# A change to a kernel

A Trainium2 kernel in raw Bass. Each change is traced through the code before it is run; then its result is given, and at the end why.

## The inputs

From the reference program:

~~~python
D_MODEL = 1024
BATCH = 1
SEQ = 512
DEPTH = 1
ATTN_HEADS = 8
ATTN_HEAD_DIM = 64
ATTN_WIDTH = ATTN_HEADS * ATTN_HEAD_DIM
HGRN_HEADS = 8
HGRN_HEAD_DIM = 64
HGRN_WIDTH = HGRN_HEADS * HGRN_HEAD_DIM
MIX_WIDTH = ATTN_WIDTH + HGRN_WIDTH
IN_SIZES = (ATTN_WIDTH, ATTN_WIDTH, ATTN_WIDTH, HGRN_WIDTH, HGRN_WIDTH, HGRN_WIDTH, HGRN_WIDTH)
IN_WIDTH = sum(IN_SIZES)
MOBA_BLOCK = 256
MOBA_TOPK = 3
Q_BLOCK = 64
HGRN_CHUNK = 64
N_BUCKETS = 32
MAX_DISTANCE = 128
N_GROUPS = 4
EXPERTS_PER_GROUP = 4
N_EXPERTS = N_GROUPS * EXPERTS_PER_GROUP
EXPERT_TOPK = 2
D_EXPERT = 512
LN_EPS = 1e-5
RMS_EPS = 1e-6
DEEPNORM_ALPHA = (2.0 * DEPTH) ** 0.25
DEEPNORM_BETA = (8.0 * DEPTH) ** -0.25
kernel_name = 'hybrid_moba_hgrn2_hiermoe_deepnorm'
_drawn_inputs = setup_inputs
def setup_inputs(seed: int = 0) -> dict:
    key = jax.random.key(seed)
    ks = jax.random.split(key, 20)
    f32 = jnp.float32
    nrm = lambda k, shape: jax.random.normal(k, shape, f32)
    beta = DEEPNORM_BETA
    col_scale = jnp.concatenate([jnp.full((s,), sc, f32) for s, sc in
                                 zip(IN_SIZES, (1.0, 1.0, beta, 1.0, 1.0, beta, 1.0))])
    return {
        'x': nrm(ks[0], (BATCH, SEQ, D_MODEL)),
        'w_in': nrm(ks[1], (DEPTH, D_MODEL, IN_WIDTH)) * D_MODEL ** -0.5 * col_scale,
        't5_bias': nrm(ks[2], (N_BUCKETS, ATTN_HEADS)) * 0.5,
        'hgrn_lb_logits': nrm(ks[3], (DEPTH + 1, HGRN_WIDTH)) * 0.5,
        'hgrn_norm_w': 1.0 + 0.01 * nrm(ks[4], (DEPTH, HGRN_WIDTH)),
        'w_o': nrm(ks[5], (DEPTH, MIX_WIDTH, D_MODEL)) * MIX_WIDTH ** -0.5 * beta,
        'ln1_g': 1.0 + 0.01 * nrm(ks[6], (DEPTH, D_MODEL)),
        'ln1_b': 0.01 * nrm(ks[7], (DEPTH, D_MODEL)),
        'w_group': nrm(ks[8], (DEPTH, D_MODEL, N_GROUPS)) * D_MODEL ** -0.5,
        'b_group': 0.01 * nrm(ks[9], (DEPTH, N_GROUPS)),
        'w_expert': nrm(ks[10], (DEPTH, N_GROUPS, D_MODEL, EXPERTS_PER_GROUP)) * D_MODEL ** -0.5,
        'b_expert': 0.01 * nrm(ks[11], (DEPTH, N_GROUPS, EXPERTS_PER_GROUP)),
        'w_gate': nrm(ks[12], (DEPTH, N_EXPERTS, D_MODEL, D_EXPERT)) * D_MODEL ** -0.5,
        'w_up': nrm(ks[13], (DEPTH, N_EXPERTS, D_MODEL, D_EXPERT)) * D_MODEL ** -0.5,
        'w_down': nrm(ks[14], (DEPTH, N_EXPERTS, D_EXPERT, D_MODEL)) * D_EXPERT ** -0.5 * beta,
        'ln2_g': 1.0 + 0.01 * nrm(ks[15], (DEPTH, D_MODEL)),
        'ln2_b': 0.01 * nrm(ks[16], (DEPTH, D_MODEL)),
    }
def setup_inputs(seed=0):
    import zlib
    import numpy as np
    out = dict(_drawn_inputs(seed))
    spreads = {}
    factors = {'t5_bias': 3.17,
     'hgrn_lb_logits': 2.69,
     'hgrn_norm_w': 8.0,
     'ln1_g': 4.435,
     'ln1_b': 4.144,
     'b_group': 8.0,
     'b_expert': 8.0,
     'ln2_g': 5.722,
     'ln2_b': 5.715}
    for name, (base, spread) in spreads.items():
        noise = np.random.default_rng([zlib.crc32(name.encode()), seed]).standard_normal(out[name].shape)
        drawn = base * np.exp(spread * noise) if base else spread * noise
        out[name] = jnp.asarray(drawn.astype(out[name].dtype))
    for name, factor in factors.items():
        out[name] = (out[name] * factor).astype(out[name].dtype)
    return out
~~~

## The kernel

This version passes the check below. Parts that the changes do not touch are left out, as marked.

~~~python
import math
from contextlib import ExitStack
import numpy as np
import concourse.bass as bass
from concourse import mybir
F32 = mybir.dt.float32
F32R = mybir.dt.float32r
I32 = mybir.dt.int32
U32 = mybir.dt.uint32
ALU = mybir.AluOpType
ACT = mybir.ActivationFunctionType
AX = mybir.AxisListType
P = 128
SEQ, D, WIDTH, HEADS, DH = 512, 1024, 512, 8, 64
T = SEQ // P
KD = D // P
PAIRS = HEADS // 2
CH = 64
NCH = SEQ // CH
N_BUCKETS, MAX_DISTANCE = 32, 128
NG, EPG, NE, DE = 4, 4, 16, 512
NL = NG + NE
LN_EPS, RMS_EPS = 1e-5, 1e-6
ALPHA = 2.0 ** 0.25
SCALE = DH ** -0.5
BIG = 1.0e30
STRIP = SEQ + P
F_FLOOR = 2.0 ** -63
CAP = 128
ROUNDS = SEQ // CAP - 1
OV_SLOTS = [0, 1, 2, 9, 10, 11]
PAD_PAIR = 4 * SEQ
UNIT = 2048
RING = 12
WBUF = 3
MIX_RING = 3
BLOCKS = [4, 3, 5, 6, 0, 2, 1]
WIN_UNITS = 2 * len(BLOCKS)
WO_UNITS = 4
MIX_UNITS = WIN_UNITS + WO_UNITS
LEVELS = [32, 16, 8, 4, 2, 1]
LEVEL_SLOTS = [7, 6, 8, 9, 7, 6]
GROUPS = 4 * (1 + len(LEVELS))
C_ID, C_TRI, C_ONE = 0, P, 2 * P
C_MASK = 3 * P
C_SCAN = C_MASK + 64 * (1 + len(LEVELS))
C_W4 = C_SCAN + SEQ
C_E16 = C_W4 + 4
C_PAIR = C_E16 + NE
C_PAD = C_PAIR + 4 * T
NC = C_PAD + 2 * NE
# ... lines 52 to 78 left out
def build(nc, t, out):
    with ExitStack() as ctx:
        def sb(name, shape, dt=F32):
            return ctx.enter_context(nc.sbuf_tensor(name, shape, dt))
        def sem(name):
            return ctx.enter_context(nc.semaphore(name))
        def sems(name, n):
            return [sem(f"{name}{i}") for i in range(n)]
        x1_dram = nc.dram_tensor("x1_dram", (SEQ, D), F32).ap()
        pair_dram = nc.dram_tensor("pair_dram", (2 * SEQ, D), F32).ap()
        slot_dram = nc.dram_tensor("slot_dram", (SEQ * NE, 2), I32).ap()
        strip_dram = nc.dram_tensor("strip_dram", (HEADS, STRIP), F32).ap()
# ... lines 91 to 95 left out
        misc = sb("misc", [P, 5120])
        cst = sb("cst", [P, NC])
# ... lines 98 to 109 left out
        def flat(slot):
            return ring[:, slot, :]
        x_tok = ring[:, 10:12, :].rearrange("p a (b d) -> p (a b) d", d=D)
        hq = flat(3).rearrange("p (a s) -> p a s", a=PAIRS)
        hk = flat(4).rearrange("p (a s) -> p a s", a=PAIRS)
        hb = flat(5).rearrange("p (a s) -> p a s", a=PAIRS)
        wlev = [flat(n).rearrange("p (a s) -> p a s", a=PAIRS) for n in LEVEL_SLOTS]
        qe = flat(8).rearrange("p (a s) -> p a s", a=PAIRS)
        logf = flat(9).rearrange("p (a s) -> p a s", a=PAIRS)
        ke_tok = flat(9).rearrange("p (i c) -> p i c", i=T)
        amat = flat(10).rearrange("p (g n) -> p g n", g=4)
        hv = flat(11).rearrange("p (i c) -> p i c", i=T)
        mix_r = flat(3).rearrange("p (i c) -> p i c", i=T)
        sq = flat(6)
        state = misc[:, 0:1024].rearrange("p (b a v) -> p b a v", b=2, a=PAIRS)
        gate = misc[:, 1024:3072].rearrange("p (i c) -> p i c", i=T)
        aq = flat(5).rearrange("p (a s) -> p a s", a=PAIRS)
        aq_hi, aq_lo = act_hi[:, 4:8, :], act_lo[:, 4:8, :]
        ak_hi, ak_lo = act_hi[:, 0:4, :], act_lo[:, 0:4, :]
        av = flat(7).rearrange("p (i c) -> p i c", i=T)
        strips = ring[:, 8:10, :].rearrange("p a (h n) -> p (a h) n", n=SEQ)
        mix_a = misc[:, 1024:3072].rearrange("p (i c) -> p i c", i=T)
        strip_sb = misc[0:HEADS, 3072:3072 + STRIP]
        x_res = ring[:, 9:11, :].rearrange("p a (b d) -> p (a b) d", d=D)
        lng = flat(11)[:, 0:D]
        lnb = flat(11)[:, D:2 * D]
        x1t = misc[:, 0:2048].rearrange("p (b k t) -> p b k t", b=2, k=KD)
        wr = misc[:, 2048:2048 + KD * NL].rearrange("p (k n) -> p k n", k=KD)
        rt = misc[:, 2304:5120]
        tab = misc[0:N_BUCKETS + 1, 4096:4104]
        hot = misc[0:N_BUCKETS + 1, 4104:4104 + STRIP]
        e_hi = act_hi[:, 0:4, :].rearrange("p (b k) t -> p b (k t)", b=2)
        e_lo = act_lo[:, 0:4, :].rearrange("p (b k) t -> p b (k t)", b=2)
        h_hi, h_lo = act_hi[:, 4, :], act_lo[:, 4, :]
        f_x1 = ring[:, 3:5, :].rearrange("p a (b d) -> p (a b) d", d=D)
        f_g, f_b = flat(5)[:, 0:D], flat(5)[:, D:2 * D]
        xg = misc[:, 0:2048].rearrange("p (b d) -> p b d", b=2)
        gs = misc[:, 2048:2560]
        hh = misc[:, 2560:3072]
        yb = misc[:, 3072:5120].rearrange("p (b d) -> p b d", b=2)
        NU = HEADS * T
        def unit(n):
            return 2 * (n // (2 * T)) + n % 2, (n // 2) % T
        def o_off(i):
            return P * (i * (i + 1) // 2)
        def p_buf(h, i):
            return flat(10 + h % 2)[:, o_off(i):o_off(i) + P * (i + 1)]
        def pt_buf(h, i):
            if h % 2 == 0:
                return flat(4)[:, o_off(i):o_off(i) + P * (i + 1)]
            if i < 3:
                return flat(10)[:, 1280 + o_off(i):1280 + o_off(i) + P * (i + 1)]
            return flat(4)[:, 1280:1280 + P * (i + 1)]
        def f_pair(i):
            return flat(6 + i)
# ... lines 165 to 185 left out
        def rcol(*shape):
            n = int(np.prod(shape))
            v = rt[:, T * NE + r_at[0]:T * NE + r_at[0] + n]
            r_at[0] += n
            names = "abcd"[:len(shape)]
            return v.rearrange("p (%s) -> p %s" % (" ".join(names), " ".join(names)), **dict(zip(names, shape)))
        r_msk = rt[:, 0:T * NE].rearrange("p (i e) -> p i e", i=T)
        r_l, r_m, r_g, r_gh, r_e, r_tmp = rcol(T, NL), rcol(T, 1), rcol(T, NG), rcol(T, NG), rcol(T, EPG), rcol(T, EPG)
        r_gsum, r_gw, r_top, r_top2 = rcol(T, 1), rcol(T, 1), rcol(T, 1), rcol(T, 1)
        r_h, r_sel, r_pos, r_t16, r_adr, r_cnt = rcol(2, T, EPG), rcol(2, T, NE), rcol(T, NE), rcol(T, NE), rcol(T, 2), rcol(1)
        r_ge, r_ee = r_g, r_e
        psum = ctx.enter_context(nc.psum_tensor("psum", [P, 8, 512], F32))
        s_ident, s_const, s_x, s_lb, s_small = sem("s_ident"), sem("s_const"), sem("s_x"), sem("s_lb"), sem("s_small")
        s_raw = sems("s_raw", RING)
        s_hi, s_lo, s_used = sem("s_hi"), sem("s_lo"), sem("s_used")
        s_xt, s_xthi, s_xtlo = sem("s_xt"), sem("s_xthi"), sem("s_xtlo")
        s_evac = sem("s_evac")
        s_dve, s_pool = sem("s_dve"), sem("s_pool")
        s_lbready, s_lnf, s_kk, s_scan = sem("s_lbready"), sem("s_lnf"), sem("s_kk"), sem("s_scan")
        s_eb, s_d, s_ed, s_qe, s_ke = sem("s_eb"), sem("s_d"), sem("s_ed"), sem("s_qe"), sem("s_ke")
        s_w, s_zero = sem("s_w"), sem("s_zero")
        s_ket, s_ketok, s_kv, s_state = sem("s_ket"), sem("s_ketok"), sem("s_kv"), sem("s_state")
        s_prod, s_copied, s_qkhi, s_qklo, s_av = sem("s_prod"), sem("s_copied"), sem("s_qkhi"), sem("s_qklo"), sem("s_av")
        s_sq, s_ms, s_sqrt, s_r, s_gate = sem("s_sq"), sem("s_ms"), sem("s_sqrt"), sem("s_r"), sem("s_gate")
        s_tab, s_strip, s_stripsb, s_stripd, s_strips = sem("s_tab"), sem("s_strip"), sem("s_stripsb"), sem("s_stripd"), sem("s_strips")
        s_score, s_logit, s_prob, s_pt, s_ptsb, s_pv, s_mixa = sem("s_score"), sem("s_logit"), sem("s_prob"), sem("s_pt"), sem("s_ptsb"), sem("s_pv"), sem("s_mixa")
        s_mixt, s_mixthi, s_mixtlo = sem("s_mixt"), sem("s_mixthi"), sem("s_mixtlo")
        s_wo, s_xres, s_ln, s_lnw, s_var, s_std, s_x1 = sem("s_wo"), sem("s_xres"), sem("s_ln"), sem("s_lnw"), sem("s_var"), sem("s_std"), sem("s_x1")
        s_x1out, s_x1t, s_x1tsb, s_logits, s_wr = sem("s_x1out"), sem("s_x1t"), sem("s_x1tsb"), sem("s_logits"), sem("s_wr")
        s_inter, s_mixr, s_flag = sem("s_inter"), sem("s_mixr"), sem("s_flag")
        s_cent, s_x1last, s_finlast, s_sel, s_lin, s_rexp, s_mask, s_pos, s_addr = sem("s_cent"), sem("s_x1last"), sem("s_finlast"), sem("s_sel"), sem("s_lin"), sem("s_rexp"), sem("s_mask"), sem("s_pos"), sem("s_addr")
        s_pads, s_slotw, s_slots = sem("s_pads"), sem("s_slotw"), sem("s_slots")
        s_out, s_eps, s_x1n, s_rneed, s_memz, s_half = sem("s_out"), sem("s_eps"), sem("s_x1n"), sem("s_rneed"), sem("s_memz"), sem("s_half")
        s_gidx, s_sidx, s_st1, s_st2, s_bn, s_lg, s_res = sem("s_gidx"), sem("s_sidx"), sem("s_st1"), sem("s_st2"), sem("s_bn"), sem("s_lg"), sem("s_res")
        s_fw, s_facc, s_fl, s_fn, s_fm = sem("s_fw"), sem("s_facc"), sem("s_fl"), sem("s_fn"), sem("s_fm")
        s_xg = sems("s_xg", 2)
# ... lines 222 to 232 left out
        wd = t["w_down"].rearrange("e (p c) d -> e p (c d)", p=P)
        def bank(b, n=512):
            return psum[:, b, 0:n]
        def banks(b, n):
            return psum[:, b:b + n, :].rearrange("p b n -> p (b n)")
        def turned(ap):
            return ap.rearrange("p (n q) -> p n q", q=P)[:, :, ::-1]
        block = ctx.enter_context(nc.Block())
        @block.sync
        def _(sp):
            def mixer_unit(u):
                if u >= MIX_RING:
                    sp.wait_ge(s_lo, u - MIX_RING + 1)
                dst = ring[:, u % MIX_RING, :]
                if u < WIN_UNITS:
                    k = 4 * (u % 2)
                    sp.dma_start(dst.rearrange("p (k n) -> p k n", k=4), w_in[:, k:k + 4, BLOCKS[u // 2], :]).then_inc(s_raw[u % MIX_RING], 16)
                else:
                    k = 2 * (u - WIN_UNITS)
                    sp.dma_start(dst.rearrange("p (k n) -> p k n", k=2), w_o[:, k:k + 2, :]).then_inc(s_raw[u % MIX_RING], 16)
            mixer_unit(0)
            sp.dma_start(ident, t["c_main"][:, C_ID:C_ID + P]).then_inc(s_ident, 16)
            sp.dma_start(x_tok, t["x"].rearrange("(i p) d -> p i d", p=P)).then_inc(s_x, 16)
            mixer_unit(1)
            sp.dma_start(cst[:, P:NC], t["c_main"][:, P:NC]).then_inc(s_const, 16)
            mixer_unit(2)
            with nc.allow_non_contiguous_dma(reason="a few small parameters"):
                sp.dma_start(lb2, t["hgrn_lb_logits"].rearrange("r (a p) -> p r a", p=P)).then_inc(s_lb, 16)
            sp.dma_start(tab[0:N_BUCKETS, :], t["t5_bias"]).then_inc(s_tab, 16)
            sp.dma_start(rbias[:, 0:NG], t["b_group"].broadcast_to((P, NG))).then_inc(s_small, 16)
            sp.dma_start(rbias[:, NG:NL], t["b_expert"].broadcast_to((P, NE))).then_inc(s_small, 16)
            sp.dma_start(hot, t["c_hot"]).then_inc(s_tab, 16)
            sp.dma_start(nw[:, :], t["hgrn_norm_w"].broadcast_to((P, WIDTH))).then_inc(s_small, 16)
            for u in range(3, 6):
                mixer_unit(u)
            sp.wait_ge(s_stripsb, 2)
            sp.dma_start(strip_dram, strip_sb).then_inc(s_stripd, 16)
            for u in range(6, 14):
                mixer_unit(u)
            sp.wait_ge(s_av, T)
            sp.wait_ge(s_stripd, 16)
            for h in range(HEADS):
                skew = bass.AP(tensor=strip_dram.tensor, offset=h * STRIP, ap=[[1, P], [1, SEQ]])
# ... lines 276 to 278 left out
            def expert_unit(m, e_g, e_d, slot):
                kind, half = m
                src, e = {"g": (wg, e_g), "u": (wu, e_g), "d": (wd, e_d)}[kind]
                sp.dma_start(ring[:, slot, :], src[bass.ds(e, 1), :, half * UNIT:(half + 1) * UNIT].rearrange("a p n -> (a p) n")).then_inc(s_raw[slot], 16)
            sp.wait_ge(s_mixtlo, KD)
            sp.dma_start(x_res, t["x"].rearrange("(i p) d -> p i d", p=P)).then_inc(s_xres, 16)
            sp.dma_start(lng, t["ln1_g"].broadcast_to((P, D))).then_inc(s_lnw, 16)
            sp.dma_start(lnb, t["ln1_b"].broadcast_to((P, D))).then_inc(s_lnw, 16)
            sp.dma_start(wr[:, :, 0:NG], t["w_group"].rearrange("(p k) g -> p k g", p=P)).then_inc(s_wr, 16)
            for g in range(NG):
# ... lines 289 to 324 left out
            sp.dma_start(f_x1, x1_dram.rearrange("(i p) d -> p i d", p=P)).then_inc(s_xo, 16)
            sp.dma_start(f_g, t["ln2_g"].broadcast_to((P, D))).then_inc(s_fw, 16)
            sp.dma_start(f_b, t["ln2_b"].broadcast_to((P, D))).then_inc(s_fw, 16)
            sp.wait_ge(s_flag, 2)
            over = sp.value_load(over_i[0:1, 0:1], min_val=0, max_val=1)
# ... lines 330 to 356 left out
        def _(pool):
# ... lines 358 to 360 left out
            pool.tensor_tensor(wlev[1].rearrange("p a (c s) -> p (a c) s", s=CH), b_ch,
                               b_ch[:, :, CH - 1:CH].broadcast_to((P, PAIRS * NCH, CH)), ALU.subtract).then_inc(s_d, 1)
            for l, m in enumerate(LEVELS):
                if l == 1:
                    pool.wait_ge(s_ket, T)
                elif l == 2:
                    pool.wait_ge(s_inter, NCH)
                elif l == 3:
                    pool.wait_ge(s_kv, NCH - 1)
                elif l >= 4:
                    pool.wait_ge(s_prod, 4 * (l - 4) + 8)
                src = hb.rearrange("p a (n s) -> p (a n) s", s=2 * m)
                pool.tensor_tensor(wlev[l].rearrange("p a (n s) -> p (a n) s", s=2 * m), src,
# ... lines 374 to 379 left out
            pool.wait_ge(s_const, 16)
            pool.tensor_copy(pad_i[:, :, :].rearrange("p e r -> p (e r)"), cst[:, C_PAD:C_PAD + 2 * NE]).then_inc(s_pool, 1)
            pool.tensor_copy(rec_i[:, :, :, :].rearrange("p i k r -> p (i k r)"), cst[:, C_PAIR:C_PAIR + 4 * T]).then_inc(s_pool, 1)
            pool.wait_ge(s_pool, 2)
            for r in range(SEQ // P):
# ... lines 385 to 399 left out
            def gather(e):
                if e >= 2:
                    pool.wait_ge(s_et, e - 1)
                pool.indirect_dma_start(out=xg[:, e % 2, :], out_offset=None, in_=x1_dram,
                                        in_offset=bass.IndirectOffsetOnAxis(ap=slots[:, e, 0:1].bitcast(U32), axis=0)).then_inc(s_xg[e % 2], 16)
            gather(0)
            gather(1)
# ... lines 407 to 416 left out
            with pool.If(over > 0):
                pool.sem_inc(s_ov["free"], 1)
                with pool.Fori(0, ROUNDS * NE) as i:
                    pool.wait_ge(s_ov["idx"], 16 * i + 16)
                    pool.sem_inc(s_ov["turn"], 1)
                    pool.indirect_dma_start(out=xg[:, 0, :], out_offset=None, in_=x1_dram,
                                            in_offset=bass.IndirectOffsetOnAxis(ap=ov_rec[:, 0:1].bitcast(U32), axis=0)).then_inc(s_ov["xg"], 16)
                    pool.wait_ge(s_ov["ysb"], i + 1)
                    pool.sem_inc(s_ov["turn"], 1)
# ... lines 426 to 433 left out
        def _(pe):
            def three(dst, lh, ll, rh, rl, first, last, done=None):
                pe.matmul(dst, lh, rh, start=first, stop=False, skip_group_check=True)
                pe.matmul(dst, lh, rl, start=False, stop=False, skip_group_check=True)
                return pe.matmul(dst, ll, rh, start=False, stop=last, skip_group_check=True)
# ... lines 439 to 444 left out
            def project(n):
                base = 4 * (n % 2)
                by_channel = BLOCKS[n] in (0, 1, 3, 4)
                for u in (2 * n, 2 * n + 1):
                    pe.wait_ge(s_lo, u + 1)
                    w = u % WBUF
                    for kk in range(4):
                        k = 4 * (u % 2) + kk
                        if n == 0:
                            pe.wait_ge(s_xtlo, max(k + 1, 4))
                        for j in range(4):
                            ws = slice(kk * WIDTH + j * P, kk * WIDTH + (j + 1) * P)
# ... lines 457 to 461 left out
                            else:
                                ins = three(bank(base + j), act_hi[:, k, ts], act_lo[:, k, ts], w_hi[:, w, wr_], w_lo[:, w, wr_], first, last)
                    ins.then_inc(s_used, 1)
            for n in range(4):
                if n == 1:
# ... lines 467 to 469 left out
                if n == 1:
                    pe.wait_ge(s_tab, 32)
                    pe.wait_ge(s_flag, 1)
                    pe.matmul(psum[0:HEADS, 7, 0:512], tab, hot[:, 0:512], start=True, stop=True).then_inc(s_strip, 1)
                    pe.matmul(psum[0:HEADS, 6, 0:P], tab, hot[:, 512:STRIP], start=True, stop=True).then_inc(s_strip, 1)
                    pe.wait_ge(s_stripsb, 2)
                project(n)
            pe.wait_ge(s_ke, 1)
            pe.wait_ge(s_evac, 3)
            for i in range(T):
                if i >= 2:
                    pe.wait_ge(s_ketok, i - 1)
                for a in range(PAIRS):
                    last = pe.transpose(psum[:, 2 + i % 2, a * P:(a + 1) * P], wlev[1][:, a, i * P:(i + 1) * P], ident)
                last.then_inc(s_ket, 1)
            def products(g):
                lev, q = g // 4, g % 4
                pg, par = q // 2, q % 2
                rows = slice(64 * par, 64 * par + 64)
                if g >= 2:
                    pe.wait_ge(s_copied, g - 1)
                w = CH if lev == 0 else CH // 2
                for hh2 in range(2):
                    a = 2 * pg + hh2
                    for c in range(NCH):
                        cs = slice(c * CH, (c + 1) * CH)
                        if lev == 0:
                            lhs, rhs = hk[rows, a, cs], hq[rows, a, cs]
                        else:
                            m = LEVELS[lev - 1]
                            lhs = wlev[lev - 1][rows, a, cs]
                            rhs = lhs.rearrange("p (n s) -> p n s", s=2 * m)[:, :, m:2 * m]
                        o = psum[64 * (c % 2):64 * (c % 2) + 64, g % 2, hh2 * 4 * w + (c // 2) * w:hh2 * 4 * w + (c // 2 + 1) * w]
                        last = pe.matmul(o, lhs, rhs, start=(hh2 == 0 and c < 2), stop=True, skip_group_check=True)
                last.then_inc(s_prod, 1)
            pe.wait_ge(s_evac, 4)
            pe.wait_ge(s_qe, 1)
            pe.wait_ge(s_zero, 1)
            for c in range(NCH):
                rows = slice(64 * (c % 2), 64 * (c % 2) + 64)
                if c < NCH - 1:
                    if c == 0:
                        pe.wait_ge(s_ketok, T)
                    if c >= 2:
                        pe.wait_ge(s_state, c - 1)
                    for h in range(HEADS):
                        out_rows, hs = slice(64 * (h % 2), 64 * (h % 2) + 64), slice(h * DH, (h + 1) * DH)
                        last = pe.matmul(psum[out_rows, 2 + c % 2, hs], ke_tok[rows, c // 2, hs], hv[rows, c // 2, hs],
                                         start=(h < 2), stop=True, skip_group_check=True)
                    last.then_inc(s_kv, 1)
                if c == 4:
                    pe.wait_ge(s_w, 1)
                products(c)
                if c >= 1:
                    pe.wait_ge(s_state, c)
                for a in range(PAIRS):
                    last = pe.matmul(psum[rows, 4 + c // 2, a * P:(a + 1) * P], qe[:, a, c * CH:(c + 1) * CH],
                                     state[:, c % 2, a, :], start=(a == 0), stop=False, skip_group_check=True)
                last.then_inc(s_inter, 1)
            for g in range(8, GROUPS):
                if g % 4 == 0:
                    pe.wait_ge(s_w, g // 4)
                products(g)
            pe.wait_ge(s_copied, GROUPS)
            for i in range(T):
                for h in range(HEADS):
                    a, par = h // 2, h % 2
                    for c in range(2):
                        rows = slice(64 * c, 64 * c + 64)
                        at = (a % 2) * 256 + i * CH
                        last = pe.matmul(psum[rows, 4 + i, h * DH:(h + 1) * DH], amat[rows, 2 * (a // 2) + par, at:at + CH],
                                         hv[rows, i, h * DH:(h + 1) * DH], start=False, stop=(h == HEADS - 1), skip_group_check=True)
                last.then_inc(s_av, 1)
            pe.wait_ge(s_copied, GROUPS)
            project(4)
            pe.wait_ge(s_r, T)
            project(5)
# ... lines 547 to 564 left out
            def probs_t(n):
                h, i = unit(n)
                pe.wait_ge(s_prob, n + 1)
                if n >= 2:
                    pe.wait_ge(s_ptsb, n - 1)
                for j in range(i + 1):
                    last = pe.transpose(psum[:, 6 + n % 2, j * P:(j + 1) * P], p_buf(h, i)[:, j * P:(j + 1) * P], ident)
                last.then_inc(s_pt, 1)
            def values(n):
                h, i = unit(n)
                pe.wait_ge(s_ptsb, n + 1)
                for j in range(i + 1):
                    last = pe.matmul(psum[:, i, h * DH:(h + 1) * DH], pt_buf(h, i)[:, j * P:(j + 1) * P], av[:, j, h * DH:(h + 1) * DH],
                                     start=(j == 0), stop=(j == i), skip_group_check=True)
                last.then_inc(s_pv, 1)
# ... lines 580 to 602 left out
            for q in range(WO_UNITS):
# ... lines 604 to 606 left out
                for i in range(T):
# ... lines 608 to 614 left out
                    if q == WO_UNITS - 1 and i < T - 1:
                        ins.then_inc(s_wo, 1)
                ins.then_inc(s_used, 1)
            pe.wait_ge(s_wr, 16 * 5)
            for i in range(T + 1):
# ... lines 620 to 640 left out
            def transpose_x(e, b):
                pe.wait_ge(s_xg[b], 8 * (e - b) + 16)
                if not (isinstance(e, int) and e == 0):
                    pe.wait_ge(s_etlo, e)
                for k in range(KD):
                    last = pe.transpose(psum[:, k // 4, (k % 4) * P:(k % 4 + 1) * P], xg[:, b, k::KD], ident)
                last.then_inc(s_et, 1)
            def in_unit(dst, b, half, v0, j):
                pe.wait_ge(s_lo, MIX_UNITS + v0 + 1 + 12 * j)
                w = v0 % WBUF
                for kk in range(4):
                    k = 4 * half + kk
                    xs = slice(k * P, (k + 1) * P)
                    ws = slice(kk * DE, (kk + 1) * DE)
                    last = three(bank(dst), e_hi[:, b, xs], e_lo[:, b, xs], w_hi[:, w, ws], w_lo[:, w, ws], k == 0, k == KD - 1)
                last.then_inc(s_used, 1)
            def transpose_h(s):
                pe.wait_ge(s_h, s)
                for c in range(4):
                    last = pe.transpose(psum[:, 4, c * P:(c + 1) * P], hh[:, c::4], ident)
                last.then_inc(s_ht, 1)
            def down_unit(half, v0, j):
                pe.wait_ge(s_lo, MIX_UNITS + v0 + 1 + 12 * j)
                w = v0 % WBUF
                for cc in range(2):
                    c = 2 * half + cc
                    hs = slice(c * P, (c + 1) * P)
                    for dhalf in range(2):
                        ws = slice(cc * D + dhalf * 512, cc * D + dhalf * 512 + 512)
                        last = three(bank(5 + dhalf), h_hi[:, hs], h_lo[:, hs], w_hi[:, w, ws], w_lo[:, w, ws], c == 0, c == 3)
                last.then_inc(s_used, 1)
            def step(s0, j, following=True):
                s, b, v = s0 + 2 * j, s0 % 2, 4 + 6 * (s0 - 1)
                pe.wait_ge(s_etlo, s + 1)
# ... lines 675 to 733 left out
        def _(act):
            def hi(u):
                act.wait_ge(s_raw[u % MIX_RING], 16 * (u // MIX_RING) + 16)
                if u >= WBUF:
                    act.wait_ge(s_used, u - WBUF + 1)
                act.activation(w_hi[:, u % WBUF, :], ring[:, u % MIX_RING, :], ACT.Copy).then_inc(s_hi, 1)
# ... lines 740 to 773 left out
            def level(l):
                m = LEVELS[l]
                act.wait_ge(s_d, l + 2)
                v = flat(LEVEL_SLOTS[l]).rearrange("p (n s) -> p n s", s=2 * m)
                act.activation(v[:, :, 0:m], v[:, :, 0:m], ACT.Exp, scale=-1.0).then_inc(s_ed, 1)
                act.activation(v[:, :, m:2 * m], v[:, :, m:2 * m], ACT.Exp).then_inc(s_ed, 1)
            level(0)
            hi(9)
            act.wait_ge(s_used, 8)
            act.activation(misc[:, 1024:3072], banks(4, 4), ACT.Sigmoid).then_inc(s_evac, 1)
            hi(10)
            act.wait_ge(s_scan, PAIRS)
            for i in range(T):
                act.wait_ge(s_ket, i + 1)
                act.activation(ke_tok[:, i, :], bank(2 + i % 2), ACT.Copy).then_inc(s_ketok, 1)
            for l in range(1, len(LEVELS)):
                level(l)
            for i in range(T):
                act.wait_ge(s_av, i + 1)
                if i >= 1:
                    act.wait_ge(s_ms, i)
                act.activation(sq[:, 0:512], bank(4 + i), ACT.Square).then_inc(s_sq, 1)
            act.wait_ge(s_ms, T + 1)
            act.activation(rs, ms, ACT.Sqrt).then_inc(s_sqrt, 1)
# ... lines 798 to 807 left out
            for a in range(PAIRS):
                act.activation(ak_hi[:, a, :], bank(a), ACT.Copy).then_inc(s_qkhi, 1)
            def q_hi(a):
                act.activation(aq_hi[:, a, :], aq[:, a, :], ACT.Copy).then_inc(s_qkhi, 1)
            q_hi(0)
            def probs(n):
                h, i = unit(n)
                act.wait_ge(s_logit, n + 1)
                col = h * T + i
                act.activation(p_buf(h, i), p_buf(h, i), ACT.Exp, scale=-1.0, bias=nmax[:, col:col + 1], accum_out=psums[:, col:col + 1]).then_inc(s_prob, 1)
            def pt_copy(n):
                h, i = unit(n)
                act.wait_ge(s_pt, n + 1)
                if h >= 2:
                    act.wait_ge(s_pv, n - 2 * T + 1)
                act.activation(pt_buf(h, i), psum[:, 6 + n % 2, 0:P * (i + 1)], ACT.Copy).then_inc(s_ptsb, 1)
            for n in range(0, NU + 2, 2):
                if n < NU:
# ... lines 826 to 834 left out
            for n in range(KD):
                k = (4 + n) % KD
                act.wait_ge(s_mixt, n + 1)
                src = bank(4 + n % 4).rearrange("p (i q) -> p i q", q=P) if k >= 4 else turned(bank(4 + n % 4))
                act.activation(act_hi[:, k, :].rearrange("p (i q) -> p i q", q=P), src, ACT.Copy).then_inc(s_mixthi, 1)
            hi(17)
            def ehi(v0, j):
                slot = (v0 + 3) % RING
                before = 1 + v0 // RING + (MIX_UNITS // MIX_RING if slot < MIX_RING else 0)
                act.wait_ge(s_raw[slot], 16 * before + 16 * j)
                act.wait_ge(s_used, MIX_UNITS + v0 - WBUF + 1 + 12 * j)
                act.activation(w_hi[:, v0 % WBUF, :], ring[:, slot, :], ACT.Copy).then_inc(s_hi, 1)
# ... lines 847 to 849 left out
            def x1t_copy(i):
                act.wait_ge(s_x1t, i + 1)
                if i >= 2:
                    act.wait_ge(s_logits, i - 1)
                act.activation(misc[:, (i % 2) * D:(i % 2) * D + D], banks(2 * i, 2), ACT.Copy).then_inc(s_x1tsb, 1)
            for i in range(T):
                act.wait_ge(s_var, i + 1)
# ... lines 857 to 868 left out
            def xt_hi(e, b):
                act.wait_ge(s_et, e + 1)
                act.activation(e_hi[:, b, :], banks(0, 2), ACT.Copy).then_inc(s_ethi, 1)
            def silu(e, v0, j):
                act.wait_ge(s_used, MIX_UNITS + v0 + 12 * j)
                act.activation(gs, bank(2), ACT.Silu).then_inc(s_silu, 1)
            def ht_hi(s):
                act.wait_ge(s_ht, s)
                act.activation(h_hi, bank(4), ACT.Copy).then_inc(s_hthi, 1)
            def y_out(e, b, v0, j):
                act.wait_ge(s_used, MIX_UNITS + v0 + 12 * j)
                if not (isinstance(e, int) and e < 2):
                    act.wait_ge(s_yout[b], 8 * (e - b))
                act.activation(yb[:, b, :], banks(5, 2), ACT.Copy).then_inc(s_y, 1)
            def step(s0, j, following=True, ahead=True):
                s, b, v = s0 + 2 * j, s0 % 2, 4 + 6 * (s0 - 1)
                ht_hi(s)
# ... lines 886 to 915 left out
            with act.If(over > 0):
                act.wait_ge(s_yout[0], 16 * (NE // 2))
                with act.Fori(0, ROUNDS * NE) as i:
                    act.wait_ge(s_ov["xt"], i + 1)
                    act.activation(flat(6)[:, 0:D], banks(0, 2), ACT.Copy).then_inc(s_ov["xtsb"], 1)
                    act.wait_ge(s_ov["gu"], i + 1)
                    act.activation(gs, bank(2), ACT.Silu).then_inc(s_ov["silu"], 1)
                    act.wait_ge(s_ov["ht"], i + 1)
                    act.activation(flat(7)[:, 0:512], bank(4), ACT.Copy).then_inc(s_ov["htsb"], 1)
                    act.wait_ge(s_ov["y"], i + 1)
                    act.activation(yb[:, 0, :], banks(5, 2), ACT.Copy).then_inc(s_ov["ysb"], 1)
# ... lines 927 to 934 left out
        def _(dve):
            links = [0]
            def link(ins):
                links[0] += 1
                ins.then_inc(s_dve, 1)
                dve.wait_ge(s_dve, links[0])
            def lo(u):
                dve.wait_ge(s_hi, u + 1)
                if u >= WBUF:
                    dve.wait_ge(s_used, u - WBUF + 1)
                dve.tensor_tensor(w_lo[:, u % WBUF, :], ring[:, u % MIX_RING, :], w_hi[:, u % WBUF, :].bitcast(F32), ALU.subtract).then_inc(s_lo, 1)
# ... lines 946 to 949 left out
            for k in range(KD):
                dve.wait_ge(s_xthi, k + 1)
                dve.tensor_tensor(act_lo[:, k, :], bank(k), act_hi[:, k, :].bitcast(F32), ALU.subtract).then_inc(s_xtlo, 1)
            dve.wait_ge(s_lb, 16)
            link(dve.tensor_tensor(lbm, lb2[:, 0, :], lb2[:, 1, :], ALU.max))
# ... lines 955 to 969 left out
            for a in range(PAIRS):
                dve.tensor_scalar(hk[:, a, :], qe[:, a, :], noml[:, a:a + 1], oml[:, a:a + 1], ALU.mult, ALU.add).then_inc(s_kk, 1)
            for a in range(PAIRS):
                dve.wait_ge(s_lnf, a + 2)
                dve.tensor_tensor_scan(hb[:, a, :], cst[:, C_SCAN:C_SCAN + SEQ], logf[:, a, :], 0.0, ALU.mult, ALU.add).then_inc(s_scan, 1)
            lo(5)
            lo(6)
            dve.wait_ge(s_evac, 2)
            dve.wait_ge(s_eb, 1)
            dve.tensor_tensor(flat(8), flat(8), flat(3), ALU.mult).then_inc(s_qe, 1)
            dve.wait_ge(s_ed, 1)
            dve.wait_ge(s_kk, PAIRS)
            dve.tensor_tensor(flat(6), flat(6), flat(4), ALU.mult).then_inc(s_ke, 1)
            lo(7)
            dve.memset(misc[:, 0:1024], 0.0).then_inc(s_zero, 1)
            dve.memset(flat(10), 0.0).then_inc(s_memz, 1)
            lo(8)
            def level(l):
                m = LEVELS[l]
                dve.wait_ge(s_ed, 2 * l + 3)
                view = lambda f: f.rearrange("p (n s) -> p n s", s=2 * m)
                v, k, q = view(flat(LEVEL_SLOTS[l])), view(flat(4)), view(flat(3))
                dve.tensor_tensor(v[:, :, 0:m], v[:, :, 0:m], k[:, :, 0:m], ALU.mult).then_inc(s_half, 1)
                dve.tensor_tensor(v[:, :, m:2 * m], v[:, :, m:2 * m], q[:, :, m:2 * m], ALU.mult).then_inc(s_w, 1)
            def keep(g):
                lev = g // 4
                dve.wait_ge(s_prod, g + 1)
                if g == 0:
                    dve.wait_ge(s_memz, 1)
                if lev > 0:
                    dve.wait_ge(s_copied, g - 3)
                mask = cst[:, C_MASK + 64 * lev:C_MASK + 64 * lev + 64].bitcast(U32)
                if lev == 0:
                    dst = amat[:, g % 4, :].rearrange("p (n t) -> p n t", t=CH)
                    dve.copy_predicated(dst, mask.rearrange("p (a t) -> p a t", a=1).broadcast_to((P, 8, CH)),
                                        bank(g % 2).rearrange("p (n t) -> p n t", t=CH)).then_inc(s_copied, 1)
                else:
                    m = LEVELS[lev - 1]
                    dst = amat[:, g % 4, :].rearrange("p (n b t) -> p n b t", n=8, t=2 * m)[:, :, :, m:2 * m]
                    mask = mask.rearrange("p (a b t) -> p a b t", a=1, t=2 * m)[:, :, :, m:2 * m]
                    dve.copy_predicated(dst, mask.broadcast_to((P, 8, CH // (2 * m), m)),
                                        bank(g % 2, 256).rearrange("p (n b t) -> p n b t", n=8, t=m)).then_inc(s_copied, 1)
            level(0)
            lo(9)
            lo(10)
            dve.wait_ge(s_eb, 2)
            dve.wait_ge(s_zero, 1)
            for c in range(NCH):
                keep(c)
                if c == 3:
                    level(1)
                if c < NCH - 1:
                    dve.wait_ge(s_kv, c + 1)
                    if c >= 1:
                        dve.wait_ge(s_inter, c)
                    for hh2 in range(2):
                        rows = slice(64 * hh2, 64 * hh2 + 64)
                        now, nxt = state[rows, c % 2, :, rows], state[rows, (c + 1) % 2, :, rows]
                        dec = flast[rows, :, c:c + 1].broadcast_to((64, PAIRS, 64))
                        dve.tensor_tensor(nxt, now, dec, ALU.mult).then_inc(s_st1, 1)
                    for hh2 in range(2):
                        rows = slice(64 * hh2, 64 * hh2 + 64)
                        nxt = state[rows, (c + 1) % 2, :, rows]
                        kv = bank(2 + c % 2).rearrange("p (a v) -> p a v", a=PAIRS)[rows, :, rows]
                        dve.wait_ge(s_st1, 2 * c + 1 + hh2)
                        ins = dve.tensor_tensor(nxt, nxt, kv, ALU.add)
                        if hh2 == 0:
                            ins.then_inc(s_st2, 1)
                    ins.then_inc(s_state, 1)
                    dve.wait_ge(s_state, c + 1)
                    dve.wait_ge(s_st2, c + 1)
            for g in range(8, GROUPS):
                keep(g)
                if g % 4 == 1 and g // 4 < len(LEVELS):
                    level(g // 4)
            for i in range(T):
                dve.wait_ge(s_sq, i + 1)
                dve.tensor_reduce(ms[:, 8 * i:8 * i + 8], sq[:, 0:512].rearrange("p (h v) -> p h v", v=DH), AX.X, ALU.add).then_inc(s_ms, 1)
            dve.wait_ge(s_ms, T)
            dve.tensor_scalar(ms, ms, 1.0 / DH, RMS_EPS, ALU.mult, ALU.add).then_inc(s_ms, 1)
            dve.wait_ge(s_sqrt, 1)
            link(dve.reciprocal(rs, rs))
            for i in range(T):
                scale = rs[:, 8 * i:8 * i + 8].rearrange("p (h a) -> p h a", a=1).broadcast_to((P, HEADS, DH))
                dve.tensor_tensor(mix_r[:, i, :].rearrange("p (h v) -> p h v", v=DH), bank(4 + i).rearrange("p (h v) -> p h v", v=DH),
                                  scale, ALU.mult).then_inc(s_r, 1)
            dve.wait_ge(s_gate, T)
            for i in range(T):
                dve.wait_ge(s_r, i + 1)
                dve.tensor_tensor(mix_r[:, i, :], mix_r[:, i, :], gate[:, i, :], ALU.mult).then_inc(s_mixr, 1)
# ... lines 1060 to 1062 left out
            for a in range(PAIRS):
                dve.wait_ge(s_qkhi, a + 1)
                dve.tensor_tensor(ak_lo[:, a, :], bank(a), ak_hi[:, a, :].bitcast(F32), ALU.subtract).then_inc(s_qklo, 1)
            def q_lo(a):
                dve.wait_ge(s_qkhi, PAIRS + a + 1)
                dve.tensor_tensor(aq_lo[:, a, :], aq[:, a, :], aq_hi[:, a, :].bitcast(F32), ALU.subtract).then_inc(s_qklo, 1)
# ... lines 1069 to 1096 left out
            def elo(v0, j):
                slot = (v0 + 3) % RING
                dve.wait_ge(s_hi, MIX_UNITS + v0 + 1 + 12 * j)
                dve.wait_ge(s_used, MIX_UNITS + v0 - WBUF + 1 + 12 * j)
                dve.tensor_tensor(w_lo[:, v0 % WBUF, :], ring[:, slot, :], w_hi[:, v0 % WBUF, :].bitcast(F32), ALU.subtract).then_inc(s_lo, 1)
# ... lines 1102 to 1105 left out
            def shift_scale(i):
                link(dve.reciprocal(rstd[:, i:i + 1], rstd[:, i:i + 1]))
                return dve.scalar_tensor_tensor(out=nmr[:, i:i + 1], in0=mv[:, i, 0:1], scalar=-1.0, in1=rstd[:, i:i + 1], op0=ALU.mult, op1=ALU.mult)
            def norm_tail(x, i, g, b, ready, std, pieces=1):
                dve.scalar_tensor_tensor(out=x, in0=x, scalar=mv[:, i, 0:1], in1=g, op0=ALU.subtract, op1=ALU.mult).then_inc(s_cent, 1)
                dve.wait_ge(std, i + 1)
                link(dve.reciprocal(rstd[:, i:i + 1], rstd[:, i:i + 1]))
                dve.wait_ge(s_cent, 1 if ready is s_x1last else 2)
                w = D // pieces
                for q in range(pieces):
                    xs = slice(q * w, (q + 1) * w)
                    dve.scalar_tensor_tensor(out=x[:, xs], in0=x[:, xs], scalar=rstd[:, i:i + 1], in1=b[:, xs], op0=ALU.mult, op1=ALU.add).then_inc(ready, 1)
            def stats(x, i):
                for half in range(2):
                    dve.bn_stats(bst[:, i, half, :], x[:, 512 * half:512 * half + 512]).then_inc(s_bn, 1)
            def routed(i):
                dve.wait_ge(s_logits, i + 1)
                dve.tensor_tensor(r_l[:, i, :], psum[:, 2 * i, 0:NL], rbias, ALU.add).then_inc(s_lin, 1)
            dve.wait_ge(s_small, 48)
            for i in range(T + 1):
                if i < T:
# ... lines 1127 to 1130 left out
                    for half in range(2):
                        xs = x_res[:, i, 512 * half:512 * half + 512]
                        dve.scalar_tensor_tensor(out=xs, in0=xs, scalar=ALPHA, in1=bank(2 * i + half), op0=ALU.mult, op1=ALU.add).then_inc(s_res, 1)
                if 1 <= i < T:
                    dve.wait_ge(s_std, i)
# ... lines 1136 to 1151 left out
            def bc(ap, n):
                return ap.broadcast_to((P, T, n))
# ... lines 1154 to 1159 left out
            def first_max(e, hot, top):
                link(dve.tensor_reduce(top, e, AX.X, ALU.max))
                link(dve.tensor_tensor(hot, e, bc(top, 4), ALU.is_equal))
                link(dve.tensor_tensor(hot, hot, bc(w4, 4), ALU.mult))
                link(dve.tensor_reduce(r_m, hot, AX.X, ALU.max))
                link(dve.tensor_tensor(hot, hot, bc(r_m, 4), ALU.is_equal))
# ... lines 1166 to 1178 left out
            for k in range(2):
                ins = dve.tensor_tensor(r_sel[:, k].rearrange("p t (g e) -> p t g e", g=NG),
                                        r_h[:, k].rearrange("p t (a e) -> p t a e", a=1).broadcast_to((P, T, NG, EPG)), in_group, ALU.mult)
                if k == 0:
                    ins.then_inc(s_sel, 1)
            link(ins)
            dve.wait_ge(s_sel, 1)
# ... lines 1186 to 1203 left out
            def xt_lo(e, b):
                dve.wait_ge(s_ethi, e + 1)
                dve.tensor_tensor(e_lo[:, b, :], banks(0, 2), e_hi[:, b, :].bitcast(F32), ALU.subtract).then_inc(s_etlo, 1)
            def hidden(e, v0, j):
                dve.wait_ge(s_used, MIX_UNITS + v0 + 12 * j)
                dve.wait_ge(s_silu, e + 1)
                dve.tensor_tensor(hh, bank(3), gs, ALU.mult).then_inc(s_h, 1)
            def step(s0, j, following=True, ahead=True):
                s, b, v = s0 + 2 * j, s0 % 2, 4 + 6 * (s0 - 1)
                dve.wait_ge(s_hthi, s)
                dve.tensor_tensor(h_lo, bank(4), h_hi.bitcast(F32), ALU.subtract).then_inc(s_htlo, 1)
                elo(v + 3, j)
                elo(v + 4, j)
# ... lines 1217 to 1237 left out
            dve.wait_ge(s_hthi, NE)
            dve.tensor_tensor(h_lo, bank(4), h_hi.bitcast(F32), ALU.subtract).then_inc(s_htlo, 1)
            dve.wait_ge(s_flag, 2)
            over = dve.value_load(over_i[0:1, 0:1], min_val=0, max_val=1)
            with dve.If(over > 0):
                with dve.Fori(0, ROUNDS * NE) as i:
                    dve.wait_ge(s_ov["silu"], i + 1)
                    dve.tensor_tensor(hh, bank(3), gs, ALU.mult).then_inc(s_ov["h"], 1)
            dve.wait_ge(s_ft, 1)
            dve.wait_ge(s_fw, 32)
# ... lines 1248 to 1269 left out
SHAPES = {
# ... lines 1271 to 1274 left out
def kernel(**inputs):
# ... lines 1276 to 1282 left out
    for n, a in laid.items():
        arrays["in_" + n] = a
        t[n] = nc.dram_tensor("in_" + n, a.shape, mybir.dt.from_np(a.dtype), kind="ExternalInput").ap()
    out = nc.dram_tensor("out", (SEQ, D), F32, kind="ExternalOutput").ap()
# ... lines 1287 to 1289 left out
~~~

## The check

Each version is built for the chip and then run in the instruction-level simulator with its race detector on. The run must end, and the outputs must be finite and agree with the reference within bounds. A version can fail by a data race, a semaphore race, a deadlock, NaN or inf, wrong values, a read of memory that it has not written, or a refusal by the build. The simulator fills memory that was never written with NaN and refuses most reads of bytes that still belong to an earlier tile. The race detector takes semaphore waits and drains, with what follows from them, as order. Queue order serves between TensorE's matmuls and transposes, except in the row-tile case below; on another engine it does not order a compute instruction's write after an earlier compute instruction's read, whatever the distance. It also counts as data races, when nothing orders them, two engines on one PSUM bank and 32-partition quadrant, reads included; two matmuls from different row tiles of one tiling mode into one bank and quadrant; and two Pool instructions in which different Q7 cores both read or both write the same 16 partitions, the cores being counted from each operand's start partition. A wait on an engine's compute instruction covers its earlier compute instructions. Most reads of SBUF or PSUM bytes last written under another tensor's name are refused, padding included.

## Change 1, to the kernel above

~~~diff
--- before.py
+++ after.py
@@ -129,6 +129,7 @@
         av = flat(7).rearrange("p (i c) -> p i c", i=T)
         strips = ring[:, 8:10, :].rearrange("p a (h n) -> p (a h) n", n=SEQ)
         mix_a = misc[:, 1024:3072].rearrange("p (i c) -> p i c", i=T)
+        qz = misc[:, 3072:5120].rearrange("p (a c h t) -> p a c h t", a=PAIRS, c=NCH, h=2)
         strip_sb = misc[0:HEADS, 3072:3072 + STRIP]
         x_res = ring[:, 9:11, :].rearrange("p a (b d) -> p (a b) d", d=D)
         lng = flat(11)[:, 0:D]
@@ -203,7 +204,7 @@
         s_dve, s_pool = sem("s_dve"), sem("s_pool")
         s_lbready, s_lnf, s_kk, s_scan = sem("s_lbready"), sem("s_lnf"), sem("s_kk"), sem("s_scan")
         s_eb, s_d, s_ed, s_qe, s_ke = sem("s_eb"), sem("s_d"), sem("s_ed"), sem("s_qe"), sem("s_ke")
-        s_w, s_zero = sem("s_w"), sem("s_zero")
+        s_w, s_qz, s_zero = sem("s_w"), sem("s_qz"), sem("s_zero")
         s_ket, s_ketok, s_kv, s_state = sem("s_ket"), sem("s_ketok"), sem("s_kv"), sem("s_state")
         s_prod, s_copied, s_qkhi, s_qklo, s_av = sem("s_prod"), sem("s_copied"), sem("s_qkhi"), sem("s_qklo"), sem("s_av")
         s_sq, s_ms, s_sqrt, s_r, s_gate = sem("s_sq"), sem("s_ms"), sem("s_sqrt"), sem("s_r"), sem("s_gate")
@@ -482,25 +483,27 @@
                 for a in range(PAIRS):
                     last = pe.transpose(psum[:, 2 + i % 2, a * P:(a + 1) * P], wlev[1][:, a, i * P:(i + 1) * P], ident)
                 last.then_inc(s_ket, 1)
-            def products(g):
-                lev, q = g // 4, g % 4
+            def diagonal(q):
                 pg, par = q // 2, q % 2
                 rows = slice(64 * par, 64 * par + 64)
-                if g >= 2:
-                    pe.wait_ge(s_copied, g - 1)
-                w = CH if lev == 0 else CH // 2
+                if q >= 2:
+                    pe.wait_ge(s_copied, q - 1)
                 for hh2 in range(2):
                     a = 2 * pg + hh2
                     for c in range(NCH):
                         cs = slice(c * CH, (c + 1) * CH)
-                        if lev == 0:
-                            lhs, rhs = hk[rows, a, cs], hq[rows, a, cs]
-                        else:
-                            m = LEVELS[lev - 1]
-                            lhs = wlev[lev - 1][rows, a, cs]
-                            rhs = lhs.rearrange("p (n s) -> p n s", s=2 * m)[:, :, m:2 * m]
-                        o = psum[64 * (c % 2):64 * (c % 2) + 64, g % 2, hh2 * 4 * w + (c // 2) * w:hh2 * 4 * w + (c // 2 + 1) * w]
-                        last = pe.matmul(o, lhs, rhs, start=(hh2 == 0 and c < 2), stop=True, skip_group_check=True)
+                        o = psum[64 * (c % 2):64 * (c % 2) + 64, q % 2, hh2 * 256 + (c // 2) * CH:hh2 * 256 + (c // 2 + 1) * CH]
+                        last = pe.matmul(o, hk[rows, a, cs], hq[rows, a, cs], start=(hh2 == 0 and c < 2), stop=True, skip_group_check=True)
+                last.then_inc(s_prod, 1)
+            def products(g):
+                lev, a = g // 4 - 1, g % 4
+                pe.wait_ge(s_copied, g - 1)
+                pe.wait_ge(s_w, lev + 1)
+                pe.wait_ge(s_qz, 8 * lev + 2 * a + 2)
+                for c in range(NCH):
+                    o = psum[64 * (c % 2):64 * (c % 2) + 64, g % 2, (c // 2) * CH:(c // 2 + 1) * CH]
+                    last = pe.matmul(o, wlev[lev][:, a, c * CH:(c + 1) * CH], qz[:, a, c, :, :].rearrange("p h t -> p (h t)"),
+                                     start=(c < 2), stop=True, skip_group_check=True)
                 last.then_inc(s_prod, 1)
             pe.wait_ge(s_evac, 4)
             pe.wait_ge(s_qe, 1)
@@ -517,9 +520,10 @@
                         last = pe.matmul(psum[out_rows, 2 + c % 2, hs], ke_tok[rows, c // 2, hs], hv[rows, c // 2, hs],
                                          start=(h < 2), stop=True, skip_group_check=True)
                     last.then_inc(s_kv, 1)
-                if c == 4:
-                    pe.wait_ge(s_w, 1)
-                products(c)
+                if c < 4:
+                    diagonal(c)
+                else:
+                    products(c)
                 if c >= 1:
                     pe.wait_ge(s_state, c)
                 for a in range(PAIRS):
@@ -527,8 +531,6 @@
                                      state[:, c % 2, a, :], start=(a == 0), stop=False, skip_group_check=True)
                 last.then_inc(s_inter, 1)
             for g in range(8, GROUPS):
-                if g % 4 == 0:
-                    pe.wait_ge(s_w, g // 4)
                 products(g)
             pe.wait_ge(s_copied, GROUPS)
             for i in range(T):
@@ -984,32 +986,45 @@
             dve.memset(misc[:, 0:1024], 0.0).then_inc(s_zero, 1)
             dve.memset(flat(10), 0.0).then_inc(s_memz, 1)
             lo(8)
-            def level(l):
+            def decayed_keys(l):
                 m = LEVELS[l]
+                dve.wait_ge(s_ed, 2 * l + 2)
+                view = lambda f: f.rearrange("p (n s) -> p n s", s=2 * m)
+                v, k = view(flat(LEVEL_SLOTS[l])), view(flat(4))
+                dve.tensor_tensor(v[:, :, 0:m], v[:, :, 0:m], k[:, :, 0:m], ALU.mult).then_inc(s_w, 1)
+            def decayed_queries(l, a):
+                m = LEVELS[l]
+                if l > 0:
+                    dve.wait_ge(s_prod, 4 * l + a + 1)
                 dve.wait_ge(s_ed, 2 * l + 3)
-                view = lambda f: f.rearrange("p (n s) -> p n s", s=2 * m)
-                v, k, q = view(flat(LEVEL_SLOTS[l])), view(flat(4)), view(flat(3))
-                dve.tensor_tensor(v[:, :, 0:m], v[:, :, 0:m], k[:, :, 0:m], ALU.mult).then_inc(s_half, 1)
-                dve.tensor_tensor(v[:, :, m:2 * m], v[:, :, m:2 * m], q[:, :, m:2 * m], ALU.mult).then_inc(s_w, 1)
+                for par in range(2):
+                    rows = slice(64 * par, 64 * par + 64)
+                    right = lambda f: f[rows, a, :].rearrange("p (c n s) -> p c n s", c=NCH, s=2 * m)[:, :, :, m:2 * m]
+                    dve.tensor_tensor(qz[rows, a, :, par, :].rearrange("p c (n t) -> p c n t", t=m), right(wlev[l]), right(hq), ALU.mult).then_inc(s_qz, 1)
             def keep(g):
-                lev = g // 4
                 dve.wait_ge(s_prod, g + 1)
                 if g == 0:
                     dve.wait_ge(s_memz, 1)
-                if lev > 0:
-                    dve.wait_ge(s_copied, g - 3)
-                mask = cst[:, C_MASK + 64 * lev:C_MASK + 64 * lev + 64].bitcast(U32)
-                if lev == 0:
-                    dst = amat[:, g % 4, :].rearrange("p (n t) -> p n t", t=CH)
+                mask = cst[:, C_MASK + 64 * (g // 4):C_MASK + 64 * (g // 4) + 64].bitcast(U32)
+                if g < 4:
+                    dst = amat[:, g, :].rearrange("p (n t) -> p n t", t=CH)
                     dve.copy_predicated(dst, mask.rearrange("p (a t) -> p a t", a=1).broadcast_to((P, 8, CH)),
                                         bank(g % 2).rearrange("p (n t) -> p n t", t=CH)).then_inc(s_copied, 1)
-                else:
-                    m = LEVELS[lev - 1]
-                    dst = amat[:, g % 4, :].rearrange("p (n b t) -> p n b t", n=8, t=2 * m)[:, :, :, m:2 * m]
-                    mask = mask.rearrange("p (a b t) -> p a b t", a=1, t=2 * m)[:, :, :, m:2 * m]
-                    dve.copy_predicated(dst, mask.broadcast_to((P, 8, CH // (2 * m), m)),
-                                        bank(g % 2, 256).rearrange("p (n b t) -> p n b t", n=8, t=m)).then_inc(s_copied, 1)
-            level(0)
+                    return
+                dve.wait_ge(s_copied, max(g - 3, 4))
+                a, m = g % 4, LEVELS[g // 4 - 1]
+                mask = mask.rearrange("p (a b t) -> p a b t", a=1, t=2 * m)[:, :, :, m:2 * m].broadcast_to((P, T, CH // (2 * m), m))
+                for par in range(2):
+                    dst = amat[:, 2 * (a // 2) + par, (a % 2) * 256:(a % 2) * 256 + 256].rearrange("p (i n s) -> p i n s", i=T, s=2 * m)[:, :, :, m:2 * m]
+                    src = bank(g % 2, 256).rearrange("p (i h n t) -> p i h n t", i=T, h=2, t=m)[:, :, par, :, :]
+                    ins = dve.copy_predicated(dst, mask, src)
+                    ins.then_inc(s_copied if par else s_half, 1)
+            dve.wait_ge(s_stripd, 16)
+            dve.memset(misc[:, 3072:5120], 0.0).then_inc(s_zero, 1)
+            decayed_keys(0)
+            dve.wait_ge(s_zero, 2)
+            for a in range(PAIRS):
+                decayed_queries(0, a)
             lo(9)
             lo(10)
             dve.wait_ge(s_eb, 2)
@@ -1017,7 +1032,9 @@
             for c in range(NCH):
                 keep(c)
                 if c == 3:
-                    level(1)
+                    decayed_keys(1)
+                if c >= 4:
+                    decayed_queries(1, c - 4)
                 if c < NCH - 1:
                     dve.wait_ge(s_kv, c + 1)
                     if c >= 1:
@@ -1040,8 +1057,10 @@
                     dve.wait_ge(s_st2, c + 1)
             for g in range(8, GROUPS):
                 keep(g)
-                if g % 4 == 1 and g // 4 < len(LEVELS):
-                    level(g // 4)
+                if g // 4 < len(LEVELS):
+                    if g % 4 == 0:
+                        decayed_keys(g // 4)
+                    decayed_queries(g // 4, g % 4)
             for i in range(T):
                 dve.wait_ge(s_sq, i + 1)
                 dve.tensor_reduce(ms[:, 8 * i:8 * i + 8], sq[:, 0:512].rearrange("p (h v) -> p h v", v=DH), AX.X, ALU.add).then_inc(s_ms, 1)
~~~

### Trace

1. Hunks in order.
 - `qz` is a new view of `misc[:, 3072:5120]`, shaped [128, a=4, c=8, h=2, t]. 2048/(4·8·2) gives t=32.
 - `s_qz` is a new semaphore.
 - PE: `products` splits into `diagonal(q)` (g 0..3, 64-row operands) and a level form (128-row operands, banks g%2, waits on `s_copied`, `s_w`, `s_qz`).
 - PE: the `s_w` waits leave the loops and move into `products`.
 - DVE: `level` splits into `decayed_keys` (`s_w`) and `decayed_queries` (`s_qz`). `keep` is rewritten, with `s_half` now on its first copy.
 - DVE: a wait on `s_stripd`, a memset of the `qz` bytes with a second `s_zero`, and new call sites in the chunk and g loops.

2. Who else owns misc 3072:5120 before the memset? `strip_sb` is rows 0:8 of 3072:3712, `tab` is 4096:4104, `hot` is 4104:4744. The strip matmuls read `tab` and `hot` and raise `s_strip`. PE then waits `s_stripsb` 2, and SP waits the same before the DMA that raises `s_stripd`. `dve.wait_ge(s_stripd, 16)` therefore follows the DMA's read of `strip_sb`; the printed `s_strip`, `s_stripsb` chain places the copies after the matmuls, though the copies' own lines are left out. All these names are views of one tensor, so no name changes. `gate` ends at 3072. Of the later views, `rt` from 2304 uses about 64+461 columns and ends near 2829; `yb` comes much later.

3. Can the `s_stripd` wait hang? SP reaches that DMA after `mixer_unit(5)`, which needs `s_lo` 3. DVE is past `lo(8)`, and PE passed `s_stripsb` 2 before project(1), which `lo(5)` already needed through `s_used` 3. Nothing in the DMA's path waits on DVE's later work.

4. Does the padded product equal the old one? `qz[rows, a, :, par, :]` holds head 2a+par on rows 64·par only; the other half of each h block stays zero from the memset. The 128-row contraction of `wlev[lev][:, a, chunk]` with 64 columns (h,t) then gives each head's own product. The right halves of `wlev` are no longer multiplied by q in place: they keep `ACT.Exp` results, which in the `wlev` operand enter as key rows. The masks select those key rows out, as they did when the rows held q values. Could those raw exponentials be infinite? The reference column taken from `hb` is in a line left out, but the same exponentials were multiplied into finite queries before. Zero times finite stays zero.

5. Indices at m=32, 8, 1. `right` gives [64, 8, 32/m, m], and the destination [64, 8, 32] splits into the same. In `keep`, dst is 256 columns as [4, 32/m, 2m] cut to m; src is 256 as [4, 2, 32/m, m] with par fixed; the mask is broadcast to [4, 32/m, m]. They agree. Destination `amat[:, 2*(a//2)+par, (a%2)*256...]` is what the final matmul reads, `2 * (a // 2) + par` and `(a % 2) * 256 + i * CH`. Three free dimensions already occur in the `r_sel` tensor_tensor, so that operand form is not new. Both SBUF inputs start at row 64·par, so they share a quadrant.

6. PE waits at first, middle and last g. g=4: `s_copied` 3, `s_w` 1, `s_qz` 2. g=8: 7, 2, 10. g=27: 26, 6, 48. `s_qz` rises by 2 per a, 8 per level: 48 in all. `s_w` rises once per level: 6. `s_copied` rises once per g: 28 = GROUPS. All are reachable.

7. Does PE see ACT's right halves, now that DVE does not rewrite them? `decayed_queries` waits `s_ed` 2l+3 and PE waits the `s_qz` that follows, so the order carries over. The zeros are covered likewise by `dve.wait_ge(s_zero, 2)`.

8. Reuse of `qz`. Level l, a overwrites what product g=4l+a read; the wait `s_prod` 4l+a+1 is exactly that product's completion. l=1, a=0: `s_prod` 5, product 4. l=5, a=3: `s_prod` 24, product 23. No overwrite precedes its reader.

9. Banks. `diagonal` q even uses rows 0:64 into bank 0, q odd rows 64:128 into bank 1, so no bank mixes row tiles. Product 4 enters bank 0 after `s_copied` 3, i.e. after keep(2), which followed product 2. keep's first copy only raises `s_half`, but the later `s_copied` of the second covers it. `start=(c < 2)` clears each 64-row half of the bank once; later chunks use disjoint columns and find clear bits. The Trainium skill's page on PSUM gives this clearing per bank and written quadrant.

10. Is the write to `amat` ordered? keep(4) writes groups 0 and 1, first written by keep(0) and keep(1); `max(g - 3, 4)` makes it wait for all four. keep(8) waits 5, i.e. keep(4). Good for the last, keep(27), waiting 24.

11. Slot reuse by Pool. l=4 refills slot 7 after `s_prod` 8: product 7 needed `s_qz` 8, so DVE's reads of `wlev[0]` are done too. l=5 waits 12, the same for `wlev[1]`. l=2 needs `s_inter` 8. Slot 3 (`hq`) becomes `mix_r` only after `s_sqrt`, which ACT raises behind later DVE work, so the DVE reads are covered.

12. Deadlock around the moved `decayed_keys(2)`, now at g=8 rather than 9? It needs `s_ed` 6, from ACT after `s_d` 4, from Pool after `s_inter` 8. The eighth inter comes after product 7 and `s_state` 7, both met before keep(8) ends. At c=4, `decayed_queries(1, 0)` needs `s_ed` 5, which rests on `s_ket` T only. No cycle.

13. One new overlap: `decayed_keys` starts at `s_ed` 2l+2, so DVE rewrites left halves while ACT still writes right halves of the same slot. The bytes are disjoint, interleaved in runs of m words (4 bytes at m=1). Neither touches the other's bytes; a detector that works on bytes has nothing to report.

14. Semaphores: `s_zero` gets two increments, both from DVE in order, and the waits for 1 stay met by the first. No printed line waits on `s_half`; any such wait in an unprinted line is unseen.

15. Weighing: no fault stands. The riskiest new access is the reuse of `qz` bytes across levels, closed by `dve.wait_ge(s_prod, 4 * l + a + 1)`, with step 13's interleaving the remaining doubt. The forecast is that the version passes.

Verdict before the run: it passes the check (chance of passing: 85 in 100).

### Result

The version passed the check.

## Why change 1 passed

A near version deadlocked:

~~~text
DeadlockException: Deadlock detected!
simulate(): machine quiescent with 57 timeline(s) still parked — deadlock:
  core 0 I-1224: parked on SemWait { wait: SyncWait { sync_type: semaphore, id: 141, ant_name: Some("s_state"), wait_mode: sem_ge_imm, wait_value: Some(5), wait_reg: None }, receive_overhead_ns: 29 }
  core 0 I-3334: parked on SemWait { wait: SyncWait { sync_type: semaphore, id: 131, ant_name: Some("s_d"), wait_mode: sem_ge_imm, wait_value: Some(4), wait_reg: None }, receive_overhead_ns: 8 }
[cut]
~~~

From that version to this one:

~~~diff
--- before.py
+++ after.py
@@ -989,5 +989,5 @@
             def decayed_keys(l):
                 m = LEVELS[l]
-                dve.wait_ge(s_ed, 2 * l + 3)
+                dve.wait_ge(s_ed, 2 * l + 2)
                 view = lambda f: f.rearrange("p (n s) -> p n s", s=2 * m)
                 v, k = view(flat(LEVEL_SLOTS[l])), view(flat(4))
@@ -997,5 +997,5 @@
                 if l > 0:
                     dve.wait_ge(s_prod, 4 * l + a + 1)
-                dve.wait_ge(s_ed, 2 * l + 4)
+                dve.wait_ge(s_ed, 2 * l + 3)
                 for par in range(2):
                     rows = slice(64 * par, 64 * par + 64)
~~~

The easiest place to break was the `s_ed` count on which DVE waits inside the chunk loop. The code decides this. `dve.wait_ge(s_ed, 1)` before `s_ke` marks the earlier increment, and ACT's `level(l)` adds two. Level l's left half is therefore ready at 2l+2 and its right half at 2l+3. `dve.wait_ge(s_ed, 2 * l + 3)` in `decayed_queries` asks for exactly the right half it reads.

The near version asked for 2l+4 there, which for l below 5 is the first exponential of level l+1. At c=4, `decayed_queries(1, c - 4)` then waited for 6, an increment made in ACT's `level(2)`. That call starts with `act.wait_ge(s_d, l + 2)`, value 4, and the message shows a wait parked on `s_d` 4. Pool raises the fourth `s_d` only after `pool.wait_ge(s_inter, NCH)`, all eight chunks. PE could not pass c=5, where `pe.wait_ge(s_state, c)` needs 5, the other wait in the message. DVE makes that fifth increment later in the same c=4 trip. This closes the cycle; DVE's own park is not in the printed part of the message.

With 2l+3, the c=4 call needs 5, which `level(1)` supplies. The other changed wait, `decayed_keys` at 2l+3 in the near version, asks only for the same level's right half and by itself closes no such cycle.

On a chip. No chip run of this version is shown, and a pass in the simulator leaves that open.

The trace in hindsight. Step 12 decided it: it followed `s_ed`, `s_d`, `s_inter` and `s_state` round the loop that deadlocked in the near version.

One claim there is false: `s_ed` 5 "rests on `s_ket` T only". Pool's `level(1)` difference does wait for `s_ket` T, but ACT reaches `level(1)` only after `hi(9)`, `hi(10)`, `s_used` 8, `s_scan` and its `s_ketok` copies. None of these needs the c=4 trip, so the conclusion stands.

The result settles step 13's doubt about interleaved halves for the checker, and step 14's about unprinted waits on `s_half`. Steps 2, 4 and 14 rested partly on left-out lines.

To carry over. When a per-level step is split into smaller calls placed inside a loop that feeds other engines, count the semaphore at each wait and check that no call asks for an increment of the next level which depends on that loop's later trips.
